# A change to a kernel

A Trainium2 kernel in raw Bass. Each change is traced through the code before it is run; then its result is given, and at the end why.

## The inputs

From the reference program:

~~~python
D_MODEL = 1024
BATCH = 1
SEQ = 512
DEPTH = 2
DEC_BATCH = 8
DEC_SEQ = 1
PAST_LEN = 1024
PAGE_SIZE = 128
ROPE_THETA = 10000.0
LN_EPS = 1e-5
NEG_INF = -1e30
ALPHA = (2 * DEPTH) ** 0.25
BETA = (8 * DEPTH) ** -0.25
N_EVEN = (DEPTH + 1) // 2
N_ODD = DEPTH // 2
WINDOW = 128
SWA_HEADS = 8
SWA_KV_HEADS = 2
SWA_HEAD_DIM = 64
SWA_GROUP = SWA_HEADS // SWA_KV_HEADS
RET_HEADS = 8
RET_DK = 64
RET_DV = 64
RET_CHUNK = 128
SWA_Q_W = SWA_HEADS * SWA_HEAD_DIM
SWA_KV_W = SWA_KV_HEADS * SWA_HEAD_DIM
RET_QK_W = RET_HEADS * RET_DK
RET_V_W = RET_HEADS * RET_DV
EVEN_SPLITS = (SWA_Q_W, SWA_KV_W, SWA_KV_W, RET_QK_W, RET_QK_W, RET_V_W, RET_V_W)
EVEN_IN_W = SWA_Q_W + 2 * SWA_KV_W + 2 * RET_QK_W + 2 * RET_V_W
EVEN_OUT_W = SWA_Q_W + RET_V_W
MLA_HEADS = 8
MLA_Q_RANK = 256
MLA_KV_RANK = 128
MLA_NOPE = 64
MLA_ROPE = 32
MLA_V = 64
MLA_IN_W = MLA_Q_RANK + MLA_KV_RANK + MLA_ROPE
MLA_ROW_W = MLA_KV_RANK + MLA_ROPE
Q_BLOCK = 128
N_MEM = 256
MEM_HEADS = 4
MOE_TOP_K = 2
~~~

The reference program's inputs, by name, type and shape:

~~~text
x_prompt: float32 [1, 512, 1024]
x_sample: float32 [8, 1, 1024]
mem_prompt: float32 [1, 256, 1024]
cache_swa_k: float32 [1, 8, 128, 2, 64]
cache_swa_v: float32 [1, 8, 128, 2, 64]
state_ret: float32 [1, 8, 8, 64, 64]
cache_mla: float32 [1, 80, 128, 160]
page_table: int32 [8, 8]
cache_mem_k: float32 [2, 8, 256, 4, 64]
cache_mem_v: float32 [2, 8, 256, 4, 64]
w_in_even: float32 [1, 1024, 2816]
swa_sink: float32 [1, 8]
ret_gn_g: float32 [1, 512]
ret_gn_b: float32 [1, 512]
w_out_even: float32 [1, 1024, 1024]
w_in_odd: float32 [1, 1024, 416]
mla_q_norm: float32 [1, 256]
mla_kv_norm: float32 [1, 128]
w_uq: float32 [1, 256, 768]
w_uk: float32 [1, 128, 8, 64]
w_uv: float32 [1, 128, 8, 64]
w_out_odd: float32 [1, 512, 1024]
w_mem_q: float32 [2, 1024, 256]
w_mem_k: float32 [2, 1024, 256]
w_mem_v: float32 [2, 1024, 256]
w_mem_o: float32 [2, 256, 1024]
moe_w_group: float32 [2, 1024, 4]
moe_b_group: float32 [2, 4]
moe_w_router: float32 [2, 1024, 16]
moe_b_router: float32 [2, 16]
moe_w_in: float32 [2, 16, 1024, 512]
moe_w_out: float32 [2, 16, 256, 1024]
ln_g: float32 [2, 3, 1024]
ln_b: float32 [2, 3, 1024]
~~~

## The kernel

This version passes the check below. Parts that the changes do not touch are left out, as marked.

~~~python
from contextlib import ExitStack
import numpy as np
import concourse.bass as bass
from concourse import mybir
F32 = mybir.dt.float32
I32 = mybir.dt.int32
U32 = mybir.dt.uint32
ALU = mybir.AluOpType
ACT = mybir.ActivationFunctionType
AX = mybir.AxisListType
P = 128
D = 1024
KD = D // P
SEQ = 512
DB = 8
T = SEQ + DB
HALF = T // 2
NT = 5
ROWS = [128, 128, 128, 128, 8]
# ... lines 20 to 24 left out
NE = 16
NPAGE = 8
ROW_W = 160
SLOTS = 5
ARENA = 20928
PIECE = 2048
EXTRA_SLOTS = 4
CLEAR_SLOTS = 2
LATE_SLOTS = 2
ALL_SLOTS = SLOTS + EXTRA_SLOTS + LATE_SLOTS
# ... lines 35 to 37 left out
BLOCKS_M = NE * CAP // P
NB = BLOCKS_M + SPILL
SCATTERED = (BLOCKS_M, BLOCKS_M - 2)
# ... lines 41 to 44 left out
LIMITS, TOKENS, UNFILLED, EPSILON, IOTA, OWN, SELECT, HEAD_CHUNK, SAMPLE_OF = 44, 52, 57, 58, 60, 192, 208, 16, 232
# ... lines 46 to 108 left out
    before = np.arange(NE)[None, :] < np.arange(NE)[:, None]
# ... lines 110 to 121 left out
def sliding_steps(n):
    out = [("S", 0), ("S", 1), ("W", 0)]
    for i in range(n):
        out += [("T", i)] + ([("S", i + 2)] if i + 2 < n else []) + [("W", i + 1), ("O", i)]
# ... lines 126 to 138 left out
def shared_before(i, t):
    return sum(not alone(n, t) for n in range(i))
# ... lines 141 to 158 left out
def memory_job(l, name, *rest):
    norm_of = {"y": ("y", 3 * l), "x": ("xT", 3 * l), "mo": ("y", 3 * l + 1), "xm": ("xT", 3 * l + 1), "kc": ("kcT", l), "ms": ("msS", l),
# ... lines 161 to 166 left out
PAGE_PE = keys("""pcT.0 pcT.1 pcT.2 pcT.3 pcT.4 pS.0 pcT.5 row.0 pcT.6 pcT.7 pS.1 row.1 pT.0 pTn.0 pT.1 pTn.1 pO.0 pO.1 pOt""")
PAGE_ACT = keys("""pcT.1 pcT.3 pcT.5 pcT.6 exp.0 exp.1 pT.0 pTn.0 pT.1 pTn.1 pO.0 pO.1""")
PAGE_DVE = keys("""pcT.0 pcT.2 pcT.4 max.0 pcT.7 scale.0 max.1 scale.1""")
GAIN_BLOCKS = 6
SP_REQUESTS = 5
def block_experts(b):
    return [(4 * b + q) // 3 for q in range(4)]
def first_block(e):
    return CAP * e // P
def last_block(e):
    return (CAP * e + CAP - 1) // P
def block_order():
    out = [("X", 0), ("H", 0), ("X", 1)]
    for b in range(BLOCKS_M):
        out += [("H", b + 1)] if b + 1 < BLOCKS_M else []
        out += [("T", b)]
        out += [("X", b + 2)] if b + 2 < BLOCKS_M else []
        out += [("Y", b)]
    return out
LATENT_ACT = keys("""xT.0 sq.1 sq.2 mkV xT.1 sq.3 oin.0 xT.2 oin.1 xT.3 sq.4 oinT.0 oin.2 xT.4 oinT.1 oin.3 oinT.2 oin.4 ukT oinT.3 oinT.4""")
LATENT_PE = [("xT", 2, 0), ("oin", 0), ("xT", 2, 1), ("oi2", 0), ("xT", 2, 2), ("oin", 1), ("xT", 2, 3), ("oinT", 0), ("oin", 2), ("xT", 2, 4), ("oinT", 1),
             ("oin", 3), ("oinT", 2), ("oin", 4), ("ukT",), ("qn", 0), ("oinT", 3), ("qn", 1), ("oinT", 4)]
# ... lines 189 to 195 stand in the diff
def psum_jobs():
    jobs = []
    jobs += [("xT", -1, t) for t in range(NT)]
    jobs += [("qa", j) for j in range(4)] + [("ka",), ("va",)]
    jobs += [("kaTok",), ("qr", 0)]
    for step, i in sliding_steps(len(SWA_BLOCKS)):
        jobs += SWA_WEAVE[i] if step == "W" else [("swa" + step, i)]
    jobs += SWA_SAMPLE
    for n in range(4):
        jobs += [("retS", n), ("retK", n)] + RET_WEAVE.get(("K", n), [])
        jobs += [("retO", n), ("retU", n)] + RET_WEAVE.get(("U", n), [])
        if n:
            jobs += [("retG", n - 1)]
    for l in range(DEPTH):
        if l == 1:
            jobs += [("mkv", 1, 0), ("mkv", 1, 1)] + [key for key in LATENT_PE if key[0] != "oi2"]
            jobs += [("qn", j) for j in (2, 3)]
            jobs += [("qrope", 0)]
            jobs += [("ql", h) for h in range(8)]
            for t in range(NT):
                jobs += ([("qrope", t)] if t else []) + ([("qrT", t - 1)] if t else [])
            jobs += [("qrT", 4)]
# ... lines 218 to 229 left out
def decoder_step(nc, io, outs):
# ... lines 231 to 235 left out
    W = []
    def last_of(key):
        return max(((*key, t) for t in range(NT)), key=lambda k: J[k])
    def piece(name, src, shape, last):
        W.append((name, src, shape, last))
# ... lines 241 to 248 left out
    for l in range(DEPTH):
# ... lines 250 to 266 left out
        for e in range(NE):
            first, last = first_block(e), last_block(e)
            for i in range(2):
                pieces.append((J[("moeH", l, first)], ("wi", l, e, i),
                               io["moe_w_in"][l, e].rearrange("(p k) n -> p k n", k=KD)[:, 4 * i:4 * i + 4, :],
                               (4, 512), ("moeH", l, last) if i else ("moeH half", l, last)))
            pieces.append((J[("moeY", l, first)], ("wo", l, e), io["moe_w_out"][l, e].rearrange("(k p) n -> p k n", p=P),
                           (2, 1024), ("moeY", l, last)))
        for first_use, *rest in sorted(pieces, key=lambda p: (p[0], p[1][-1] if p[1][0] == "wi" else 0)):
            piece(*rest)
        if l == 0:
            memory_pieces(1)
    WI = {w[0]: n for n, w in enumerate(W)}
    def order_of(last):
        return J[("moeH", *last[1:])] - 0.5 if last[0] == "moeH half" else J[last]
    PLACE, held = [], {}
    for n, (name, src, shape, last) in enumerate(W):
        slots = range(ALL_SLOTS if name[0] in ("wi", "wo") else SLOTS)
        if name in (("mk", 1), ("mv", 1)):
            slots = range(SLOTS, SLOTS + EXTRA_SLOTS)
        def free_from(q):
            released = order_of(W[held[q][-1]][3]) if q in held else -1
            if q >= SLOTS + EXTRA_SLOTS:
                return max(released, J[("rt", name[1])])
            return max(released, J[("lg", 0, NT - 2)]) if q >= SLOTS + CLEAR_SLOTS and name[1] == 0 else released
        slot = min(slots, key=free_from)
# ... lines 293 to 298 stand in the diff
        def sb(name, shape, dt=F32):
            return ctx.enter_context(nc.sbuf_tensor(name, shape, dt))
        def sem(name):
            return ctx.enter_context(nc.semaphore(name))
        PS = ctx.enter_context(nc.psum_tensor("PS", [P, 4, 1024], F32))
        ring = sb("ring", [P, SLOTS, PIECE])
        x = sb("x", [P, NT, D])
        xT = sb("xT", [P, KD, T])
        oT = xT
        ident = sb("ident", [P, P])
        cosf = sb("cosf", [P, T])
        sinf = sb("sinf", [P, T])
        rope_t = sb("rope_t", [P, NT, 64])
        band = sb("band", [P, 256])
        decay = sb("decay", [P, 8, P])
        qdec = sb("qdec", [P, 4, P])
        small = sb("small", [P, SMALL])
        lnc = sb("lnc", [P, 3 * DEPTH, 2, KD])
        route = qdec
        block_tokens = sb("block_tokens", [P, NB], U32)
        slot_dest = sb("slot_dest", [P, NB], U32)
        spill = sb("spill", [1, 1 + SPILL], I32)
        lnb = sb("lnb", [P, 2, D])
# ... lines 322 to 327 left out
        pT = sb("pT", [P, 2, 1024])
# ... lines 329 to 340 left out
        arena = sb("arena", [P, ARENA])
        at = [0]
        def part(*dims, at0=None):
            n = int(np.prod(dims))
            o = at[0] if at0 is None else at0
            if at0 is None:
                at[0] += n
                assert at[0] <= ARENA, at[0]
            v = arena[:, o:o + n]
# ... lines 350 to 386 left out
        Ss = pT[:, :, :].rearrange("p a (b c) -> p (a b c)", b=2).rearrange("p (b j e) -> p b j e", b=8, j=4)
        mem_tok = pbuf
        memF = (part(KD, 256, at0=0), pT[:, :, :].rearrange("p a (k q) -> p (a k) q", q=256))
# ... lines 390 to 396 left out
        assert at[0] <= ARENA - EXTRA_SLOTS * PIECE
# ... lines 398 to 436 left out
        slot_token = part(NB - SCATTERED[1])
        assert at[0] <= ARENA - EXTRA_SLOTS * PIECE
        y_front = part(3, 2, D, at0=4160)
        y_of = [y_front[:, t] for t in range(3)] + [pbuf, pT]
        centred_rows = [xT[:, :, :].rearrange("p k n -> p (k n)")[:, D * i:D * i + D] for i in range(4)] + [pT[:, 0, :]]
# ... lines 442 to 465 left out
        x_flat = xT[:, :, :].rearrange("p k n -> p (k n)")
        natr = x_flat[:, 0:2 * D]
        turned_pages = [pbuf[:, 0, :], pbuf[:, 1, :], x_flat[:, 2 * D:3 * D], pT[:, 0, :],
                        x_flat[:, 3 * D:4 * D], pT[:, 1, :], pbuf[:, 0, :], pbuf[:, 1, :]]
# ... lines 470 to 474 left out
        pTp = pT[:, :, :].rearrange("p a (g r) -> p a g r", g=NPAGE)
        names = ["mem_loaded", "const_in", "ident_in", "router_in", "sink_in", "gn_in", "cache_in",
                 "state_in", "newk_in", "kc_in", "vc_in", "odd_in", "ptab_in", "pages_in", "late_pages_in", "ln_in", "stored",
                 "var_ready", "rstd_ready", "x_ready", "last_ready", "swapped", "rope_done", "keys_copied", "negmax_ready", "probs_ready",
# ... lines 479 to 486 left out
        slot_landed = [sem(f"slot_landed{i}") for i in range(ALL_SLOTS)]
        x_in = [sem(f"x_in{t}") for t in range(NT)]
        xs_in = [sem(f"xs_in{i}") for i in range(3)]
        y_out = [sem(f"y_out{i}") for i in range(2)]
        y_in = [[sem(f"y_in{t}_{c}") for c in range(2)] for t in range(NT)]
        added = [sem(f"added{t}") for t in range(NT)]
        normed = [sem(f"normed{t}") for t in range(NT)]
        shared = [sem(f"shared{t}") for t in range(NT)]
        spill_s = [{n: sem(f"spill{l}_{n}") for n in ("weights_in", "xs_in", "pe", "act", "dve", "y_out", "steps", "table_in", "table", "tokens")} for l in range(DEPTH)]
        n_stored = [0]
        def pair(key):
            return PS[:, J[key] % 4, :]
        def full(eng, key):
            n = J[key]
            eng.wait_ge(pair_full[n % 4], n // 4 + 1)
        def free(ins, key):
            ins.then_inc(pair_free[J[key] % 4], 1)
        def taken(eng, key):
            n = J[key]
            eng.wait_ge(pair_free[n % 4], n // 4 + 1)
        def wait_normed(eng, i, t):
            eng.wait_ge(normed[t], i + 1)
# ... lines 509 to 532 stand in the diff
            return l * len(range(i % bufs, n, bufs)) + i // bufs + 1
        def filled_over(eng, l):
            taken(eng, ("table", l))
            return eng.value_load(spill[0:1, 0:1], min_val=0, max_val=SPILL)
        def spilled(eng, l):
            return eng.If(filled_over(eng, l) > 0)
        def request_pages(eng, b, signal):
            for i in range(b * NPAGE, b * NPAGE + NPAGE):
                r = eng.value_load(ptab[0:1, i:i + 1], min_val=0, max_val=79)
                page = io["cache_mla"][0, bass.ds(r, 1)].rearrange("o p r -> p (o r)")
                eng.dma_start(nat[:, i, :], page[:, 0:P]).then_inc(s[signal], 16)
                eng.dma_start(natr[:, 32 * i:32 * i + 32], page[:, P:ROW_W]).then_inc(s[signal], 16)
        def bank_pos(h):
            return 2 * (h % 2) + h // 2
        ATT = [("swa", i, b) for i, b in enumerate(SWA_BLOCKS)]
        ATT += [("mem0", i, b) for i, b in enumerate(MEM_BLOCKS)]
        ATT += [("mla", i, b) for i, b in enumerate(MLA_BLOCKS)]
        ATT += [("mem1", i, b) for i, b in enumerate(MEM_BLOCKS)]
        A0 = {}
        for n, (k, i, b) in enumerate(ATT):
            A0.setdefault(k, n)
        BLOCKS = {"swa": SWA_BLOCKS, "mem0": MEM_BLOCKS, "mem1": MEM_BLOCKS, "mla": MLA_BLOCKS}
        def att_key(kind, step, i):
# ... lines 556 to 559 left out
        def _(sp):
            def load(dst, src, signal):
                sp.dma_start(dst, src).then_inc(s[signal], 16)
            load(ident[:, :], io["c_ident"], "ident_in")
            for t in range(NT):
                src = io["x_prompt"][0, t * P:t * P + P] if t < 4 else io["x_sample"].rearrange("b s d -> (b s) d")
                sp.dma_start(x[0:ROWS[t], t, :], src).then_inc(x_in[t], 16)
            def released(n):
                last = W[n][3]
                if last[0] == "moeH half":
                    sp.wait_ge(s["half_hidden"], BLOCKS_M * last[1] + last[2] + 1)
                else:
                    full(sp, last)
            def load_piece(n):
                name, src, shape, last = W[n]
                slot, use, before = PLACE[n]
                if before is not None:
                    released(before)
                if name[0] in ("mk", "mv"):
                    pass
                elif slot >= SLOTS + EXTRA_SLOTS:
                    full(sp, ("rt", name[1]))
                elif slot >= SLOTS:
                    for t in (3, 4):
                        full(sp, ("y", 3 * name[1], t))
                    if name[1] == 0 and slot >= under_early_ln:
                        for t in range(NT):
                            wait_normed(sp, 1, t)
                        sp.wait_ge(xs_in[0], 16)
                    sp.wait_ge(s["states_out"], 16 * 2 * (DB + 1))
                    sp.wait_ge(s["stores_out"], 1)
                sp.dma_start(wview(name), src).then_inc(slot_landed[slot], 16)
            def spilled_weights(l, n):
                sem_ = spill_s[l]
                with spilled(sp, l):
                    for slot in range(3):
                        released(max(m for m in range(n) if PLACE[m][0] == slot))
                    for j in range(SPILL):
                        if j:
                            sp.wait_ge(sem_["pe"], PER_SPILL[l][0] * j)
                        e = sp.value_load(spill[0:1, 1 + j:2 + j], min_val=0, max_val=NE - 1)
                        sp.dma_start(ring[:, 0:2, :].rearrange("p a (k n) -> p (a k) n", n=512),
                                     io["moe_w_in"][l, bass.ds(e, 1)].rearrange("o (p k) n -> p (o k) n", k=KD)
                                     ).then_inc(sem_["weights_in"], 16)
                        sp.dma_start(ring[:, 2, :].rearrange("p (k n) -> p k n", k=2),
                                     io["moe_w_out"][l, bass.ds(e, 1)].rearrange("o (k p) n -> p (o k) n", p=P)
                                     ).then_inc(sem_["weights_in"], 16)
                    sp.wait_ge(sem_["pe"], PER_SPILL[l][0] * SPILL)
                    if l == 0:
                        sp.wait_ge(sem_["y_out"], 16 * SPILL)
            def expert_rows(l):
                for i in range(2):
                    sp.wait_ge(y_out[i], 16 * BLOCKS_M // 2 * (l + 1))
                for t in range(NT):
                    if t >= NT - 2:
                        full(sp, (("memF", 1, 1), ("mkv", 1, 1))[t - NT + 2])
                    for c in range(2):
                        first = c * T + t * P
                        sp.dma_start(y_of[t][0:ROWS[t], c, :], y_tok[l][first:first + ROWS[t], :]).then_inc(y_in[t][c], 16)
            def memory_cache(l):
                if l:
                    full(sp, ("uv", 3))
                    sp.wait_ge(s["rows_out"], 16 * NT)
                else:
                    full(sp, ("sO",))
                    sp.wait_ge(s["stores_out"], 1)
                    for par in range(2):
                        for b in range(DB):
                            sp.dma_start(ret_s[0, b].rearrange("(j t) k e -> t k j e", t=2)[par],
                                         Ss[par * 64:par * 64 + 64, b, :, :]).then_inc(s["states_out"], 16)
                        sp.dma_start(ret_p[0, 0].rearrange("(j t) k e -> t k j e", t=2)[par], S[par * 64:par * 64 + 64, :, :]
                                     ).then_inc(s["states_out"], 16)
                for b in range(DB):
                    load(Kc[:, b, :, :], io["cache_mem_k"][l, b].rearrange("(c p) h d -> p c (h d)", p=P), "kc_in")
                if l == 0:
                    sp.wait_ge(s["gated_ready"], 5)
                for b in range(DB):
                    load(Vc[:, b, :, :], io["cache_mem_v"][l, b].rearrange("(c p) h d -> p c (h d)", p=P), "vc_in")
            pages_before = WI[("out", 1, 0)]
            for n in range(len(W)):
                if W[n][0][0] == "mk":
                    full(sp, ("memT", 0, 3) if W[n][0][1] else ("swS",))
                    load(mem_tok[:, :, :], io["mem_prompt"][0].rearrange("(m p) d -> p m d", p=P), "mem_loaded")
                if W[n][0] == ("uk",):
                    spilled_weights(0, n)
                if n == pages_before:
                    sp.wait_ge(s["ptab_in"], 16)
                    sp.wait_ge(s["moe_done"], 1)
                    full(sp, ("oin", 4))
                    for b in range(SP_REQUESTS):
                        request_pages(sp, b, "pages_in")
                if W[n][0][0] == "mo":
                    memory_cache(W[n][0][1])
# ... lines 653 to 658 stand in the diff
                if n < NT - 1:
                    sp.wait_ge(s["last_ready"], n + 1)
                    sp.dma_start(dst, x[0:ROWS[t], t, :]).then_inc(s["x_stored"], 16)
                else:
                    for h in range(2):
                        sp.wait_ge(s["last_ready"], n + 1 + h)
                        sp.dma_start(dst[:, 512 * h:512 * h + 512], x[0:ROWS[t], t, 512 * h:512 * h + 512]).then_inc(s["x_stored"], 16)
            sp.wait_ge(s["x_stored"], 16 * (NT + 1))
        @block.gpsimd
        def _(pool):
            step = [0]
            def load(dst, src, signal):
                pool.dma_start(dst, src).then_inc(s[signal], 16)
            def store(dst, src):
                pool.dma_start(dst, src).then_inc(s["stored"], 16)
                n_stored[0] += 1
            def load_ln(i, into=lnb):
                load(into[:, 0, :], io["ln_g"][i // 3, i % 3].partition_broadcast(P), "ln_in")
                load(into[:, 1, :], io["ln_b"][i // 3, i % 3].partition_broadcast(P), "ln_in")
            n_rstd = [0]
            def power(v):
                n_rstd[0] += 1
                pool.wait_ge(s["var_ready"], n_rstd[0])
                pool.tensor_tensor(v, v, small[0:v.shape[0], 36:36 + v.shape[1]], ALU.pow).then_inc(s["rstd_ready"], 1)
            def gains(i, t):
# ... lines 684 to 690 left out
                full(pool, ("xT", i, t))
# ... lines 692 to 695 left out
                pool.tensor_tensor(x[0:r, t, :], x[0:r, t, :], lnb[0:r, 1, :], ALU.add).then_inc(s["x_ready"], 1)
# ... lines 697 to 701 left out
            def dispatch(l):
# ... lines 703 to 709 left out
                    pool.indirect_dma_start(xs[:, buf, :], None, x_rows[:, :],
                                            bass.IndirectOffsetOnAxis(ap=block_tokens[:, b:b + 1], axis=0)).then_inc(signal, 16)
                def rows_out(buf, b, signal):
                    pool.indirect_dma_start(y_tok[l][:, :], bass.IndirectOffsetOnAxis(ap=slot_dest[:, b:b + 1], axis=0), ybuf[:, buf, :], None,
                                            bounds_check=2 * T - 1, oob_is_err=False).then_inc(signal, 16)
                for b in range(3):
                    rows_in(b, b, xs_in[b])
                if l:
                    pool.wait_ge(s["cleared"], 16 * 9)
                for b in range(BLOCKS_M):
                    if b + 3 < BLOCKS_M:
                        full(pool, ("moeX", l, b))
                        rows_in(b % 3, b + 3, xs_in[b % 3])
                    if b < NT:
                        gains(3 * l + 1, b)
                    if b == NT:
                        pool.wait_ge(s["x_ready"], NT * (2 * l + 1))
                        load_ln(3 * l + 2)
                        if l == 0:
                            load(kvg[:, :], io["mla_kv_norm"][0].partition_broadcast(P), "odd_in")
                            pool.dma_start(qg[:, :], io["mla_q_norm"][0].rearrange("(k p) -> p k", p=P),
                                           allow_slow_non_contiguous=True).then_inc(s["odd_in"], 16)
# ... lines 732 to 747 stand in the diff
                    pool.wait_ge(sem_["tokens"], 1)
                    for j in range(SPILL):
                        if j:
                            pool.wait_ge(sem_["pe"], PER_SPILL[l][0] * j)
                        rows_in(0, BLOCKS_M + j, sem_["xs_in"])
                        if l == 0:
                            pool.wait_ge(sem_["act"], 3 * j + 3)
                            rows_out(0, BLOCKS_M + j, sem_["y_out"])
            load(cosf[:, :], io["c_cos"], "rope_in")
            load(sinf[:, :], io["c_sin"], "rope_in")
            landed(pool, ("ein", 0))
            load(band[:, :], io["c_band"], "const_in")
            load(sinkb[:, :], io["sink_by_bank"].partition_broadcast(P), "sink_in")
            for r0 in (0, 64):
                load(sinkr[r0:r0 + 64, :], io["sink_rows"].rearrange("(r o) -> r o", o=1), "sink_in")
            load(ptab[:, :], io["page_table"].rearrange("(o b) g -> o (b g)", o=1), "ptab_in")
            full(pool, ("qa", 0))
            load(small[:, :], io["c_small"], "const_in")
            load(decay[:, :, :], io["c_decay"], "const_in")
            load(qdec[:, :, :], io["c_qdec"], "const_in")
            load(rope_t[:, :, :], io["c_rope"], "const_in")
            for dst, name in ((Kw, "cache_swa_k"), (Vw, "cache_swa_v")):
# ... lines 770 to 792 left out
            for first in range(0, 2 * T, P):
                n = min(P, 2 * T - first)
                load(y_tok[1][first:first + n, :], io["c_zeros"][0:n, :], "cleared")
# ... lines 796 to 830 left out
            for l in range(DEPTH):
                if l == 1:
# ... lines 833 to 839 left out
                    pool.wait_ge(s["x_ready"], NT * 2)
# ... lines 841 to 854 left out
        def _(pe):
# ... lines 856 to 862 left out
            def unread_products(o, n, right=ident):
                for _ in range(n):
                    pe.matmul(o, ident[:, :], right[:, 0:o.shape[1]], start=True, stop=True)
            def transpose_x(i, t):
                key = ("xT", i, t)
# ... lines 868 to 887 left out
            def attention_steps(kind, score, apply):
# ... lines 889 to 905 left out
                def step_o(i):
# ... lines 907 to 910 left out
                    v = pT[:, (base + i) % 2, :].rearrange("p (c g q) -> p c g q", g=g, q=P)
                    close(apply(i, o, blocks[i], v), key)
                return {"S": step_s, "T": step_t, "O": step_o}
            def attention(kind, score, apply, order, between=None):
                steps = {**attention_steps(kind, score, apply), "W": between}
# ... lines 916 to 953 left out
            taken(pe, ("xT", -1, 4))
            xk = lambda k: xT[:, k, :]
# ... lines 956 to 962 left out
            def tokens(key, name, tiles, cols):
# ... lines 964 to 967 left out
                for n, t in enumerate(tiles):
                    for k in range(KD):
                        mm = pe.matmul(o[0:ROWS[t], n * width:n * width + width], xT[:, k, tile_cols(t)], w[:, k, cols],
# ... lines 971 to 979 left out
            def project(key):
                if key[0] in ("qr", "kr"):
                    chunks(key[0], 3 if key[0] == "qr" else 5, key[1])
                elif key[0] == "vgs":
                    o = open_(key)
                    for k in range(KD):
                        for q in range(4):
                            mm = pe.matmul(o[32 * q:32 * q + 8, 0:256], xT[:, k, tile_cols(4)], wview(("ein", 7 + q))[:, k, :],
# ... lines 988 to 1153 left out
            def state_output_back():
# ... lines 1155 to 1157 left out
                for par in range(2):
                    for i in range(2):
                        at_ = SAMPLE_OF + 8 * (2 * i + par)
                        mm = pe.matmul(o[0:8, 256 * par:256 * par + 256], small[:, at_:at_ + 8], o_state[:, i, :, :], start=(i == 0), stop=(i == 1))
# ... lines 1162 to 1192 left out
            def memory_stage(l):
# ... lines 1194 to 1196 left out
                def queries(t):
                    key = ("mq", l, t)
                    o = open_(key)
                    taken(pe, ("xT", 3 * l, t))
# ... lines 1201 to 1210 left out
                    for j in range(2):
                        for k in range(KD):
                            mm = pe.matmul(o[:, j * r:j * r + r], w[:, k, j * P:j * P + P], xT[:, k, tile_cols(t)], start=(k == 0), stop=(k == KD - 1))
# ... lines 1214 to 1295 left out
                def logits(t):
# ... lines 1297 to 1300 left out
                    taken(pe, ("xT", 3 * l + 1, t))
                    for k in range(KD):
                        q = k % 4
                        mm = pe.matmul(o[32 * q:32 * q + 32, 0:ROWS[t]], wr[:, l, k, :], xT[:, k, tile_cols(t)],
                                       start=(k < 4), stop=(k >= 4), **quarter(q))
                    close(mm, key)
                def logits_back(t):
                    key = ("rt", l)
                    o = open_(key) if t == 0 else pair(key)
                    if t == NT - 1:
                        taken(pe, ("xT", 3 * l + 1, t))
                        for k in range(KD):
                            pe.matmul(o[0:DB, t * 32:t * 32 + 20], xT[:, k, tile_cols(t)], wr[:, l, k, 0:20], start=(k == 0), stop=(k == KD - 1))
# ... lines 1314 to 1324 left out
            def experts(l):
# ... lines 1326 to 1396 left out
                def step_h(b):
# ... lines 1398 to 1404 left out
                    for c in range(2):
                        for e in sorted(set(of)):
# ... lines 1407 to 1414 left out
                def step_y(b):
# ... lines 1416 to 1418 left out
                    for e in sorted(set(of)):
# ... lines 1420 to 1434 left out
                with pe.If(spill_count > 0):
# ... lines 1436 to 1446 left out
                    win = ring[:, 0:2, :].rearrange("p a (k n) -> p (a k) n", n=512)
                    wout = ring[:, 2, :].rearrange("p (k n) -> p k n", k=2)
# ... lines 1449 to 1481 left out
            def held_blocks():
                pe.wait_ge(s["held_ready"], 2)
                for t in LAST_TILES:
# ... lines 1485 to 1487 left out
                    for i in range(2):
                        b = SCATTERED[1] + i
# ... lines 1490 to 1499 left out
            def latent_attention():
# ... lines 1501 to 1508 left out
                def oin(t, halves_of_it=range(2)):
                    key = ("oin", t)
                    if halves_of_it[0] == 0:
# ... lines 1512 to 1514 left out
                        taken(pe, ("xT", 2, t))
                    else:
                        o = pair(key)
                    for c in halves_of_it:
                        landed(pe, ("oin", c))
                        for k in range(4):
                            for q, cols in enumerate(LATENT_GROUPS if t == NT - 1 else [slice(0, 416)]):
                                mm = pe.matmul(o[32 * q:32 * q + ROWS[t], 0:cols.stop - cols.start], xT[:, 4 * c + k, tile_cols(t)],
# ... lines 1523 to 1546 left out
                steps = {"xT": transpose_x, "oin": lambda t: oin(t) if t else oin(t, [0]), "oi2": lambda t: oin(t, [1]), "oinT": oin_back, "ukT": latent_keys, "qn": lambda j: query_half(j, 0)}
# ... lines 1548 to 1646 left out
                def page_probs(i):
                    key = ("pT", i)
# ... lines 1649 to 1678 left out
                steps = {"pcT": page_latents, "pS": lambda i: open_(("pS", i)), "row": page_scores, "pT": page_probs,
# ... lines 1680 to 1699 left out
        def halves(ap):
            if ap.shape[1] == 1024:
# ... lines 1702 to 1710 left out
        def raw_gate(what, i):
            flat = xT[:, :, :].rearrange("p k n -> p (k n)")
# ... lines 1713 to 1720 left out
        def _(act):
# ... lines 1722 to 1730 left out
            def take_xT(i, tiles=range(NT)):
                for t in tiles:
                    r = ROWS[t]
                    if i >= 0:
                        key = ("xT", i, t)
                        full(act, key)
                        dst, src = lambda k: xT[:, k, tile_cols(t)], lambda k: pair(key)[:, chunk_cols(k, r)]
# ... lines 1738 to 1744 left out
                    take(("xT", i, t), xT[:, :, tile_cols(t)].rearrange("p (a k) q -> p a k q", a=2),
# ... lines 1746 to 1758 left out
            def take_memory(key):
# ... lines 1760 to 1762 left out
                elif key[0] == "mkv":
# ... lines 1764 to 1788 left out
            def take_projected(key):
                if key[0] == "qr":
                    swap(5 + key[1])
                elif key[0] == "kr":
                    swap(9 + key[1])
                elif key[0] == "vr":
                    i = key[1]
                    take(key, v_tok[:, 0:4, P + 256 * i:P + 256 * i + 256], lambda o: o.rearrange("p (t n) -> p t n", t=4))
                elif key[0] == "g":
# ... lines 1798 to 1815 left out
            def attention_steps(kind):
# ... lines 1817 to 1829 left out
                def probs_turned(i):
                    cols = blocks[i][2] * blocks[i][3]
                    take(att_key(kind, "T", i), pT[:, (base + i) % 2, 0:cols], lambda o: o[:, 0:cols])
                def outputs(i):
# ... lines 1834 to 1837 left out
                    elif kind == "swa":
# ... lines 1839 to 1883 left out
            for key in SWA_SAMPLE_ACT:
                if key[0] in ("vr", "g", "vgs"):
                    take_projected(key)
                elif key == ("raw",):
# ... lines 1888 to 1891 left out
                elif key == ("kwT",):
                    take(key, pbuf[:, 0, :], lambda o: o)
                elif key == ("swS",):
                    window_exps()
                elif key == ("swT",):
                    take(key, pTw, lambda o: o[:, 0:256].rearrange("p (i r) -> p i r", i=2))
                elif key == ("swO",):
# ... lines 1899 to 1902 left out
            for n in range(4):
                for at_ in ("K", "U"):
                    for key in RET_WEAVE.get((at_, n), []):
# ... lines 1906 to 1919 left out
            def memory_stage(l):
# ... lines 1921 to 1925 left out
                def queries(t):
                    r = ROWS[t]
                    at_ = 512 if t == NT - 1 else 0
                    take(("mq", l, t), qmT[:, :, tile_cols(t)], lambda o: o[:, at_:at_ + 2 * r].rearrange("p (c q) -> p c q", c=2))
# ... lines 1930 to 1965 left out
            def experts(l):
# ... lines 1967 to 1992 left out
                def step_y(b):
                    key = ("moeY", l, b)
                    if b >= 2:
                        act.wait_ge(y_out[b % 2], 16 * uses(BLOCKS_M, 2, l, b - 2))
# ... lines 1997 to 2013 left out
                with spilled(act, l):
                    per = PER_SPILL[l][0]
                    rows_at = spill_rows if l else ybuf[:, 0, :]
                    if l == 0:
                        act.wait_ge(y_out[0], 16 * uses(BLOCKS_M, 2, l, BLOCKS_M - 2))
                    act.wait_ge(sem_["tokens"], 1)
                    for j in range(SPILL):
# ... lines 2021 to 2025 left out
                        if j and l == 0:
                            act.wait_ge(sem_["y_out"], 16 * j)
                        act.activation(rows_at, PS[:, 2, :], ACT.Copy, scale=slot_gate[:, BLOCKS_M + j:BLOCKS_M + j + 1]).then_inc(sem_["act"], 1)
            def latent_attention():
# ... lines 2030 to 2061 left out
                steps = {"mkV": lambda: take_memory(("mkv", 1, 1)), "xT": lambda t: take_xT(2, range(t, t + 1)), "sq": spread, "oin": latent_squares, "oinT": back,
# ... lines 2063 to 2099 left out
                steps = {"pcT": page_latents, "exp": page_exps,
                         "pT": lambda i: take(("pT", i), pTp[:, i, :, :], lambda o: o.rearrange("p (g r) -> p g r", g=NPAGE)),
# ... lines 2102 to 2123 left out
        def _(dve):
# ... lines 2125 to 2369 left out
            def residual(i, t):
                r = ROWS[t]
                xt = x[0:r, t, :]
                if i == 3:
                    dve.wait_ge(s["x_ready"], NT + t + 1)
                elif i == 0:
# ... lines 2376 to 2378 left out
                if t == NT - 1:
                    for q in range(4):
                        xq = xt[:, 256 * q:256 * q + 256]
                        ins = dve.scalar_tensor_tensor(xq, xq, ALPHA, pair(key)[32 * q:32 * q + 8, 0:256], ALU.mult, ALU.add)
                    free(ins, key)
                else:
                    free(dve.scalar_tensor_tensor(xt, xt, ALPHA, pair(key)[0:r, :], ALU.mult, ALU.add), key)
# ... lines 2386 to 2397 left out
            def to_xT(i, t):
                key = ("xT", i, t)
                r = ROWS[t]
                full(dve, key)
                for k in range(SHARE, KD):
                    ins = dve.tensor_scalar(xT[:, k, tile_cols(t)], pair(key)[:, chunk_cols(k, r)], lnc[:, i, 0, k:k + 1],
                                            lnc[:, i, 1, k:k + 1], ALU.mult, ALU.add)
                ins.then_inc(shared[t], 1)
            def memory_stage(l):
# ... lines 2407 to 2414 left out
                def gains(t):
                    xt = x[0:ROWS[t], t, :]
                    full(dve, ("xT", 3 * l, t))
# ... lines 2418 to 2420 left out
                    link(dve.tensor_tensor(xt, xt, rows_of[0:ROWS[t], 0, :], ALU.mult))
                    link(dve.tensor_tensor(xt, xt, rows_of[0:ROWS[t], 1, :], ALU.add))
# ... lines 2423 to 2429 left out
            def first_add(i, t):
                r = ROWS[t]
                dve.wait_ge(s["x_ready"], NT * (2 * (i // 3)) + t + 1)
                dve.wait_ge(y_in[t][0], 16 * (i // 3 + 1))
# ... lines 2434 to 2436 left out
            def second_add(i, t):
                r = ROWS[t]
                total = sums[0:r, t % 3:t % 3 + 1]
                dve.wait_ge(y_in[t][1], 16 * (i // 3 + 1))
                link(dve.scalar_tensor_tensor(x[0:r, t, :], y_of[t][0:r, 1, :], 1.0, x[0:r, t, :], ALU.mult, ALU.add, accum_out=total))
                mean_of(t, t, total)
            def combine_latents(after):
                def finished(t):
                    r = ROWS[t]
                    scale = rstd[0:r, t, 0:1]
                    dve.wait_ge(s["root_ready"], t + 1)
                    link(dve.reciprocal(scale, scale))
                    dve.tensor_scalar(x[0:r, t, :], x[0:r, t, :], centre[0:r, t % 3:t % 3 + 1], scale, ALU.add, ALU.mult
                                      ).then_inc(normed[t], 1)
                steps = {"a": lambda t: first_add(2, t), "b": lambda t: second_add(2, t), "n": finished,
                         "x": lambda t: to_xT(2, t), "r": after}
                for key in COMBINE_DVE:
                    steps[key[0]](*key[1:])
            def combine_last():
                def summed(n):
                    t = LAST_TILES[n]
                    r = ROWS[t]
# ... lines 2459 to 2465 stand in the diff
                        taken(dve, key)
                    else:
                        for q in range(4):
                            xq = xt[:, 256 * q:256 * q + 256]
                            ins = dve.scalar_tensor_tensor(xq, pair(key)[32 * q:32 * q + r, 0:256], 1.0, xq, ALU.mult, ALU.add,
                                                           accum_out=rowmax[0:r, 0, q:q + 1])
                        free(ins, key)
                        taken(dve, key)
                        link(dve.tensor_reduce(total, rowmax[0:r, 0, :], AX.X, ALU.add))
                    mean_of(n, t, total)
                def centred_gain(n):
                    t = LAST_TILES[n]
                    r = ROWS[t]
                    dve.wait_ge(s["sum_ready"], NT + n + 1)
                    if n == 0:
                        dve.wait_ge(s["ln_in"], 32 * 6)
                    dve.scalar_tensor_tensor(centred_rows[n][0:r, :], x[0:r, t, :], centre[0:r, n % 3:n % 3 + 1], lnb[0:r, 0, :], ALU.add, ALU.mult
                                             ).then_inc(s["centred_ready"], 1)
                def finished(n):
                    t = LAST_TILES[n]
                    r = ROWS[t]
                    scale = rstd[0:r, t, 0:1]
# ... lines 2488 to 2498 left out
            lim, slot, place, kept, token_of, dest_of, gate_of = (pl[:, i] for i in range(7))
            gates = rs[:, 3:5, :].rearrange("p c t -> p (c t)")
            chosen = lambda v, n: v.unsqueeze(2).to_broadcast([P, 2 * NT, n])
            const = lambda first, n: small[:, first:first + n].unsqueeze(1).to_broadcast([P, 2 * NT, n])
            totals, spills, spills_before, spills_to = (per_e[:, i, :] for i in range(4))
            limits = small[:, LIMITS:LIMITS + STEPS]
            def router(l):
# ... lines 2506 to 2543 left out
                first = pair(key)[:, 0:NT * NE].rearrange("p (t e) -> p t e", t=NT)
                link(dve.tensor_tensor(sel, picks, first.unsqueeze(1).to_broadcast([P, 2, NT, NE]), ALU.mult))
                link(dve.tensor_reduce(slot, flat(sel), AX.X, ALU.add))
                dve.tensor_tensor(reach, chosen(slot, BLOCKS_M + 1), const(FIRST_OF_BLOCK, BLOCKS_M + 1), ALU.is_ge)
                link(dve.tensor_tensor(kept, slot, lim, ALU.is_lt))
# ... lines 2549 to 2553 left out
                link(dve.scalar_tensor_tensor(place, place, -float(P), slot, ALU.mult, ALU.add))
# ... lines 2555 to 2578 left out
                if l:
                    dve.tensor_copy(slot_token[:, 0:BLOCKS_M - SCATTERED[1]], tokens[:, SCATTERED[1]:])
# ... lines 2581 to 2599 left out
            def spilled_table(l):
# ... lines 2601 to 2606 left out
                rank, times, index, at_, any_ = (sp_pl[:, i] for i in range(5))
                step(dve.tensor_tensor(rank, slot, lim, ALU.subtract))
# ... lines 2609 to 2614 left out
                step(dve.scalar_tensor_tensor(at_, times, -float(CAP), rank, ALU.mult, ALU.add))
# ... lines 2616 to 2624 left out
                dve.tensor_tensor(hot_place, chosen(at_, P), const(IOTA, P), ALU.is_equal).then_inc(sem_["table_in"], 1)
# ... lines 2626 to 2628 left out
                if l:
                    step(dve.tensor_copy(slot_token[:, BLOCKS_M - SCATTERED[1]:], o[:, 0, :]))
# ... lines 2631 to 2633 left out
            def experts(l):
# ... lines 2635 to 2646 left out
                def features_back(b):
                    key = ("moeT", l, b)
                    full(dve, key)
                    if b >= 2:
                        full(dve, ("moeY", l, b - 2))
                    free(dve.tensor_copy(actT[:, b % 2, :, :], pair(key)[:, 0:256].rearrange("p (c q) -> p c q", c=2)), key)
                def tokens_of(dst, j, signal):
                    for t in range(NT):
                        ins = dve.tensor_scalar(dst[:, tile_cols(t)], small[:, IOTA:IOTA + ROWS[t]], float(P * t), slot_token[:, j:j + 1],
                                                ALU.add, ALU.is_equal)
                    ins.then_inc(signal, 1)
                key = ("moeX", l, 0)
                full(dve, key)
                for k in range(KD // 2, KD):
                    ins = dve.tensor_scalar(xsT[:, 0, k, :], pair(key)[:, k * P:k * P + P], lnc[:, 3 * l + 1, 0, k:k + 1],
                                            lnc[:, 3 * l + 1, 1, k:k + 1], ALU.mult, ALU.add)
                free(ins, key)
                gate_block(0)
                for b in range(BLOCKS_M):
                    features_back(b)
                    if b + 1 < BLOCKS_M:
                        gate_block(b + 1)
                    if l and b == 5:
# ... lines 2670 to 2675 stand in the diff
                    steps_s[0] += 1
                    dve.wait_ge(sem_["dve"], steps_s[0])
                with spilled(dve, l):
                    steps_s = [0]
                    per = PER_SPILL[l][0]
                    full(dve, ("moeY", l, BLOCKS_M - 1))
# ... lines 2682 to 2688 stand in the diff
                        steps_s[0] += 1
                        dve.wait_ge(sem_["pe"], per * j + 3)
                        if j:
                            dve.wait_ge(sem_["pe"], per * j)
                        dve.tensor_copy(actT[:, 0, :, :], PS[:, 3, 0:256].rearrange("p (c q) -> p c q", c=2)).then_inc(sem_["dve"], 1)
                        steps_s[0] += 1
                        if l:
                            tokens_of(spill_hot, 2 + j, sem_["dve"])
                            steps_s[0] += 1
                            for t in range(NT):
                                dve.wait_ge(sem_["pe"], per * j + 5 + t)
                                xt = x[0:ROWS[t], t, :]
                                dve.tensor_tensor(xt, PS[0:ROWS[t], t % 4, :], xt, ALU.add).then_inc(sem_["dve"], 1)
                                steps_s[0] += 1
            def latent_attention():
                dve.memset(qlS, 0.0)
                dve.memset(qrS, 0.0).then_inc(s["qrS_zero"], 1)
                def rotate(t):
                    key = ("qrope", t)
                    r = ROWS[t]
                    full(dve, key)
                    if t:
# ... lines 2711 to 2736 left out
                def gains(i):
                    if i == GAIN_BLOCKS:
                        dve.wait_ge(s["ln_in"], 32 * 3)
                    if i >= GAIN_BLOCKS:
                        t, c = divmod(i - GAIN_BLOCKS, 2)
                        xt = x[0:ROWS[t], t, :]
                        ins = dve.tensor_tensor(xt, xt, lnb[0:ROWS[t], c, :], (ALU.mult, ALU.add)[c])
                        if c:
                            ins.then_inc(s["x_ready"], 1)
# ... lines 2746 to 2797 left out
def kernel(**inputs):
# ... lines 2799 to 2816 left out
    for name, a in given.items():
        arrays[f"in_{name}_dram"] = a
        io[name] = nc.dram_tensor(f"in_{name}_dram", a.shape, _mybir.dt.from_np(a.dtype), kind="ExternalInput").ap()
    outs = [nc.dram_tensor(f"out_{i}_dram", shape, _mybir.dt.float32, kind="ExternalOutput").ap()
            for i, shape in enumerate(_OUTS)]
# ... lines 2822 to 2824 left out
~~~

## The check

Each version is built for the chip and then run in the instruction-level simulator with its race detector on. The run must end, and the outputs must be finite and agree with the reference within bounds. A version can fail by a data race, a semaphore race, a deadlock, NaN or inf, wrong values, a read of memory that it has not written, or a refusal by the build. The simulator fills memory that was never written with NaN and refuses most reads of bytes that still belong to an earlier tile.

## Change 1, to the kernel above

~~~diff
--- before.py
+++ after.py
@@ -189,7 +189,9 @@
 LATENT_GROUPS = [slice(0, P), slice(P, 2 * P), slice(2 * P, 3 * P), slice(3 * P, 416)]
 LATENT_ROWS = {2: [0], 3: [1], 4: [2, 3, 4]}
 LAST_TILES = [4, 0, 1, 2, 3]
-LAST_ADDS = [(4, 0), (0, 0), (1, 0), (4, 1), (0, 1), (2, 0), (1, 1), (3, 0), (2, 1), (3, 1)]
+LAST_LOADS = [(4, 0), (4, 1), (1, 0), (1, 1), (0, 0), (0, 1), (2, 0), (2, 1), (3, 0), (3, 1)]
+VECTOR_ADDS = [4, 0]
+POOL_ADDS = [1, 2, 3]
 LAST_DVE = [tuple(int(w) if w.isdigit() else w for w in word.split(".")) for word in
             "s.0 u.0 s.1 f.0 u.1 s.2 f.1 u.2 s.3 f.2 u.3 s.4 f.3 u.4 f.4".split()]
 COMBINE_DVE = keys("""a.0 b.0 a.1 n.0 b.1 x.0 a.2 b.2 n.1 a.3 n.2 x.1 b.3 x.2 n.3 r.2 a.4 b.4 x.3 n.4 r.3 x.4 r.4""")
@@ -293,6 +295,7 @@
         before = held.setdefault(slot, [])
         PLACE.append((slot, len(before), before[-1] if before else None))
         before.append(n)
+    LAST_SLOTS = sorted((q for q in held if q < SLOTS + EXTRA_SLOTS), key=lambda q: order_of(W[held[q][-1]][3]))[0:NT - 1]
     x_rows = nc.dram_tensor("x_rows", (T, D), F32, kind="Internal").ap()
     y_tok = [nc.dram_tensor(f"y_tok{l}", (2 * T, D), F32, kind="Internal").ap() for l in range(DEPTH)]
     with ExitStack() as ctx:
@@ -509,24 +512,25 @@
         def chunk_cols(k, r):
             c = 512 * (k // SHARE) + (k % SHARE) * r
             return slice(c, c + r)
+        def slot_view(slot, size):
+            if slot < SLOTS:
+                return ring[:, slot, 0:size]
+            if slot < SLOTS + EXTRA_SLOTS:
+                at_ = ARENA - (SLOTS + EXTRA_SLOTS - slot) * PIECE
+                return arena[:, at_:at_ + size]
+            at_ = (slot - SLOTS - EXTRA_SLOTS) * PIECE
+            return xT[:, :, :].rearrange("p k n -> p (k n)")[:, at_:at_ + size]
         def wview(name):
             n = WI[name]
             shape, slot = W[n][2], PLACE[n][0]
-            size = int(np.prod(shape))
-            if slot < SLOTS:
-                v = ring[:, slot, 0:size]
-            elif slot < SLOTS + EXTRA_SLOTS:
-                at_ = ARENA - (SLOTS + EXTRA_SLOTS - slot) * PIECE
-                v = arena[:, at_:at_ + size]
-            else:
-                at_ = (slot - SLOTS - EXTRA_SLOTS) * PIECE
-                v = xT[:, :, :].rearrange("p k n -> p (k n)")[:, at_:at_ + size]
+            v = slot_view(slot, int(np.prod(shape)))
             if len(shape) == 2:
                 v = v.rearrange("p (a b) -> p a b", a=shape[0])
             return v
         def landed(eng, name):
             n = WI[name]
             eng.wait_ge(slot_landed[PLACE[n][0]], 16 * (PLACE[n][1] + 1))
+        last_y = [slot_view(q, PIECE).rearrange("p (c d) -> p c d", c=2) for q in LAST_SLOTS] + [pT]
         under_early_ln = SLOTS + (early_ln_end - 16 * P - (ARENA - EXTRA_SLOTS * PIECE)) // PIECE
         assert under_early_ln == SLOTS + CLEAR_SLOTS
         def uses(n, bufs, l, i):
@@ -653,6 +657,13 @@
                 load_piece(n)
                 if W[n][0] == ("uq",):
                     expert_rows(0)
+            for i in range(2):
+                sp.wait_ge(y_out[i], 16 * sum(SCATTERED) // 2)
+            for t, c in LAST_LOADS:
+                if c == 0 and t < NT - 1:
+                    released(held[LAST_SLOTS[t]][-1])
+                first = c * T + t * P
+                sp.dma_start(last_y[t][0:ROWS[t], c, :], y_tok[1][first:first + ROWS[t], :]).then_inc(y_in[t][c], 16)
             spilled_weights(1, len(W))
             for n, t in enumerate(LAST_TILES):
                 dst = y_prompt[0, t * P:t * P + P] if t < 4 else y_sample.rearrange("b s d -> (b s) d")
@@ -732,16 +743,14 @@
                     if b < SCATTERED[l]:
                         taken(pool, ("moeY", l, b))
                         rows_out(b % 2, b, y_out[b % 2])
-                def add_rows(t, c):
-                    first = c * T + t * P
-                    if c:
-                        pool.wait_ge(added[t], 16)
-                    pool.dma_start(x[0:ROWS[t], t, :], y_tok[1][first:first + ROWS[t], :], accum_op=ALU.add).then_inc(added[t], 16)
                 if l:
-                    for i in range(2):
-                        pool.wait_ge(y_out[i], 16 * sum(SCATTERED) // 2)
-                    for t, c in LAST_ADDS:
-                        add_rows(t, c)
+                    for t in POOL_ADDS:
+                        xt = x[0:ROWS[t], t, :]
+                        for c in range(2):
+                            pool.wait_ge(y_in[t][c], 16 * 2)
+                            if c:
+                                pool.wait_ge(added[t], 1)
+                            pool.tensor_tensor(xt, xt, last_y[t][0:ROWS[t], c, :], ALU.add).then_inc(added[t], 1)
                 sem_ = spill_s[l]
                 with spilled(pool, l):
                     full(pool, ("moeX", l, BLOCKS_M - 1))
@@ -2459,7 +2468,7 @@
                     xt = x[0:r, t, :]
                     total = sums[0:r, n % 3:n % 3 + 1]
                     key = ("cmb", t)
-                    dve.wait_ge(added[t], 32)
+                    dve.wait_ge(added[t], 2)
                     full(dve, key)
                     if t < NT - 1:
                         free(dve.scalar_tensor_tensor(xt, pair(key)[0:r, :], 1.0, xt, ALU.mult, ALU.add, accum_out=total), key)
@@ -2670,6 +2679,15 @@
                         taken(dve, ("table", l))
                         for i in range(2):
                             tokens_of(held_rows[:, i, :], i, s["held_ready"])
+                if l:
+                    for t in VECTOR_ADDS:
+                        xt = x[0:ROWS[t], t, :]
+                        dve.wait_ge(s["x_ready"], NT * 2 + t + 1)
+                        for c in range(2):
+                            dve.wait_ge(y_in[t][c], 16 * 2)
+                            if c:
+                                dve.wait_ge(added[t], 1)
+                            dve.tensor_tensor(xt, xt, last_y[t][0:ROWS[t], c, :], ALU.add).then_inc(added[t], 1)
                 sem_ = spill_s[l]
                 def link_spilled(ins):
                     ins.then_inc(sem_["dve"], 1)
@@ -2682,7 +2700,7 @@
                     spilled_table(l)
                     if l:
                         for t in range(NT):
-                            dve.wait_ge(added[t], 32)
+                            dve.wait_ge(added[t], 2)
                     for j in range(SPILL):
                         dve.wait_ge(sem_["act"], 3 * j + 2)
                         gated_units(PS[:, 1, :], ex[:, 0, :], gate_up[:, 0, :], link_spilled).then_inc(sem_["dve"], 1)
~~~

### Trace

1. The diff in order.
 - `LAST_ADDS` becomes `LAST_LOADS`, `VECTOR_ADDS = [4, 0]` and `POOL_ADDS = [1, 2, 3]`.
 - `LAST_SLOTS` picks the four earliest-released slots below 9.
 - `slot_view` is factored out of `wview`; `last_y` is four slot views plus `pT`.
 - SP gains two `y_out` waits and ten plain loads from `y_tok[1]`, signalling `y_in[t][c]`.
 - Pool loses the accumulating DMAs and their waits, and adds tiles 1 to 3 with `tensor_tensor`.
 - DVE adds tiles 4 and 0 before its spill branch; both waits on `added` go from 32 to 2.

2. View shapes. `slot_view(q, PIECE)` is `[P, 2048]`, rearranged to `[P, 2, 1024]`. `pT` has the same shape, so `last_y[t][0:r, c, :]` is `[r, 1024]` and matches `x[0:r, t, :]`. For slot 5, `at_` is 20928 - 4*2048 = 12736; slot 8 ends at 20928. `wview` keeps its old offsets. Both operands and the output are fp32 in SBUF, legal for Pool and DVE.

3. Scatter count. `block_experts` gives (4b+q)//3, so each expert has 96 rows and BLOCKS_M = 16*96/128 = 12. `SCATTERED` is (12, 10). Each `y_out[i]` receives 6 increments in layer 0 and 5 in layer 1, or 11*16 = 176. The wait is 16*22//2 = 176, the full total. SP therefore reads `y_tok[1]` only when every scatter has landed. The Trainium skill's DMA page says only the full completion count shows landing, and this wait is on the full count. The clearing loads precede the scatters through `pool.wait_ge(s["cleared"], 16 * 9)`.

4. `y_in` counts. `expert_rows(0)` gives each semaphore 16; the new loads give it 32, and both adders wait for `16 * 2`. Could the second increment satisfy a layer-0 wait? The layer-0 readers come far upstream of the layer-1 scatters that gate the new load, so the waits are separated.

5. Which slots does `LAST_SLOTS` name? Pieces are ordered by first use: expert 0 and 1 inputs, expert 2 inputs, outputs 0 and 1, and so on. The omitted pieces hide the exact permutation, but if the four arena slots become free before the ring slots at layer 1, the first eleven expert pieces go to four arena slots, five ring slots, then slots 9 and 10. Running the greedy choice on to the end leaves:
 - one arena slot with output 10, released at moeY 8;
 - one with the first half of input 13, released just before moeH 10;
 - one with the second half of input 13, released at moeH 10;
 - one ring slot with output 12, released at moeY 9.
 All other slots release later. So tiles 0 to 2 probably sit in the arena and tile 3 in the ring.

6. Are the weights still being read? SP calls `released(held[LAST_SLOTS[t]][-1])` at c == 0 for t = 1, 0, 2, 3, before either half is loaded. For the half piece this is `half_hidden` at 12+10+1 = 23; for the others `full`, which follows the matmul. The earlier weight DMA landed before PE read it. Normal slot reuse is ordered.

7. `pT` has no release wait. Its printed uses are attention probabilities, `memF`, pages and `y_of[4]`, all before layer 1's expert stage. The 176 wait on `y_out` follows PE's expert matmuls, which follow PE's attention reads in program order. Any use by an omitted expert buffer cannot be seen. Later, `centred_rows[4]` writes `pT[:, 0, :]` for n = 4; tile 4's reads finish before `added[4]` reaches 2, waited for at n = 0. This order holds.

8. Pool adds. Tile 1: wait for `y_in[1][0]` at 32, add, `added[1]` = 1; wait for `y_in[1][1]`, wait for 1, add, reaching 2. Tiles 2 and 3 repeat it. Do these reads see the affine result in x? At b == NT the pool waits for `x_ready` at 5*3 = 15, so all five tiles are complete. The removed `y_out` waits now stand on SP, reached through `y_in`.

9. DVE adds. Tile 4 waits for `x_ready` at 15 and tile 0 for 11, matching the increment order. The second add waits for the first through `added`. `summed` and the spill branch then wait for 2 on all tiles, with the Pool supplying tiles 1 to 3. Earlier gathers from `x_rows` are complete before `y_in`, so no pending store still reads x.

10. Can the waits form a cycle? SP waits for scattered blocks 0 to 9 and PE releases up to about block 9. DVE has issued `features_back` and `gate_block` through block 11 before its new waits; `held_ready` is signalled at b = 5. The `y_in` loads precede `spilled_weights(1, len(W))` on SP. Pool enters its spill branch only after its adds, whose inputs need nothing from that branch. No cycle.

11. The spill branch. After issuing the `last_y` loads, SP runs `spilled_weights(1, len(W))`, which writes `ring[:, 0:2, :]` and `ring[:, 2, :]`. It waits for `released` on old weights in slots 0 to 2. If tile 3's slot is one of these, does anything hold the write until the load and adds end? No line on SP waits for `y_in[3]` or `added[3]` there; j = 0 has no such wait. The skill's DMA page says two DMAs on one queue are not ordered. This would be a true race whenever layer 1 overflows and the chosen ring slot is below 3.

12. Does the checked input overflow? The branch is `eng.If(filled_over(eng, l) > 0)`. There are 520*2 = 1040 choices over 16 experts, a mean of 65 against a capacity of 96. The router data is not printed. With no overflow the branch does not execute and its accesses do not exist.

13. Weighing. The ordinary path closes in counts, shapes, buffer release and progress. The riskiest new access there is the SP load into reused weight slots, closed by `released(held[LAST_SLOTS[t]][-1])`. The spill path has a likely data race, conditional on layer-1 overflow. The capacity leaves a wide margin, so a pass is forecast, with that race as the main alternative.

Verdict before the run: it passes the check (chance of passing: 70 in 100).

### Result

The version passed the check. It also gave the right result on a Trainium2 chip.

## Why change 1 passed

A near version deadlocked:

~~~text
DeadlockException: Deadlock detected!
simulate(): machine quiescent with 17 timeline(s) still parked — deadlock:
  The program has branches, so an instruction said to be still to come may never run.
  Core 0: DVE is stuck at I-13103 (EventSemaphore, just before kernel.py:2690): x_ready (Sem119) is 15 and must be >= 20. Everything found on this core that adds to it has run; DVE I-12547 (TensorTensor, kernel.py:2761) is the last in program order.
  Core 0: PE is stuck 
~~~

From that version to this one:

~~~diff
--- before.py
+++ after.py
@@ -2683,5 +2683,5 @@
                     for t in VECTOR_ADDS:
                         xt = x[0:ROWS[t], t, :]
-                        dve.wait_ge(s["x_ready"], NT * 3 + t + 1)
+                        dve.wait_ge(s["x_ready"], NT * 2 + t + 1)
                         for c in range(2):
                             dve.wait_ge(y_in[t][c], 16 * 2)
~~~

One place where this change can break, as the near version shows, is the new Vector wait before tiles 4 and 0 are added. Those adds need `x` after its affine step, and the wait must name a value that `x_ready` really reaches.

Three passes of five tiles raise it in the printed code:
- Pool gains in layer 0
- DVE gains in `latent_attention`
- Pool gains in layer 1

The layer-1 guard `pool.wait_ge(s["x_ready"], NT * (2 * l + 1))` agrees: 5*3 = 15. `dve.wait_ge(s["x_ready"], NT * 2 + t + 1)` asks for 15 for tile 4 and 11 for tile 0. These are the values after the layer-1 increments of those tiles, so the affine result stands before either add.

The near version wrote `NT * 3 + t + 1`, which is 20 for tile 4, first in `VECTOR_ADDS`. The message says exactly that: `x_ready` "is 15 and must be >= 20", and everything found that adds to it has run. PE is stuck too, but its text is cut off. The deciding rule, that a wait above the last value never ends, follows from the code's counts and the message.

The data side is held by the full `y_out` count of 176, `released(held[LAST_SLOTS[t]][-1])`, and the `y_in` waits at 32.

The trace in hindsight. The forecast was right. Step 9 decided it, with 15 and 11, supported by step 8's total of 15; it did not list all three sources of the increments, which the near run's 15 confirms. No step's conclusion proved false, but step 7's list of the printed uses of `pT` leaves out `Ss`, the layer-0 states that SP stores before the layer-0 memory caches are loaded. Step 5 rested on omitted piece order, step 7 on unseen uses of `pT`, and step 12 on unprinted router data. The passing version still contains the order step 11 suspects: `spilled_weights(1, len(W))` follows the loads with no wait for the adds. The result does not show whether overflow occurs or which slot tile 3 gets, so that race stays open; a run with layer-1 overflow is not run here.

To carry over. When adds move to another engine with a new wait on a shared cumulative semaphore, list every increment up to that point and check that the threshold is both reachable and late enough for the tile it guards.
